# A change to a kernel

A Trainium2 kernel in Tile. Each change is traced through the code before it is run; then its result is given, and at the end why.

## The inputs

From the reference program:

~~~python
D_MODEL = 2048
BATCH = 1
SEQ = 256
DEPTH = 2
N_MIXERS = 4
HEAD_DIM = 128
N_SB_HEADS = D_MODEL // HEAD_DIM
N_FOX_HEADS = D_MODEL // HEAD_DIM
SWA_HEAD_DIM = 64
N_SWA_HEADS = D_MODEL // SWA_HEAD_DIM
N_SWA_KV_HEADS = N_SWA_HEADS // 8
WINDOW = 128
MLA_HEADS = D_MODEL // 128
Q_LORA = D_MODEL // 4
KV_LORA = D_MODEL // 8
QK_NOPE = 128
QK_ROPE = 64
V_HEAD = 128
ROPE_THETA = 10000.0
MEM_LEN = 256
MEM_HEADS = 4
MEM_HEAD_DIM = 128
D_FF = ((8 * D_MODEL // 3 + 255) // 256) * 256
CONV_WIDTH = 3
NUM_BUCKETS = 32
MAX_DISTANCE = 128
Q_BLOCK = 128
EPS = 1e-6
SB_W = N_SB_HEADS * HEAD_DIM
FOX_W = N_FOX_HEADS * HEAD_DIM
SWA_W = N_SWA_HEADS * SWA_HEAD_DIM
SWA_KV_W = N_SWA_KV_HEADS * SWA_HEAD_DIM
MLA_W = MLA_HEADS * V_HEAD
MEM_W = MEM_HEADS * MEM_HEAD_DIM
kernel_name = 'hybrid_interleaved_sb_fox_swa_mla'
~~~

The reference program's inputs, by name, type and shape:

~~~text
x: float32 [1, 256, 2048]
mem: float32 [1, 256, 2048]
positions: int32 [1, 256]
rel_bias: float32 [32, 32]
attn_norm: float32 [2, 2048]
mem_norm: float32 [2, 2048]
w_mem_kv: float32 [2, 2048, 1024]
ffn_norm: float32 [2, 2048]
ffn_w_up: float32 [2, 2048, 11264]
ffn_conv_w: float32 [2, 3, 11264]
ffn_conv_b: float32 [2, 11264]
ffn_w_down: float32 [2, 5632, 2048]
final_norm: float32 [2048]
sb_w_in: float32 [1, 2048, 6656]
sb_w_out: float32 [1, 2560, 2048]
fox_w_in: float32 [1, 2048, 6672]
fox_b_f: float32 [1, 16]
fox_w_out: float32 [1, 2560, 2048]
swa_w_in: float32 [0, 2048, 3072]
swa_sinks: float32 [0, 32]
swa_w_out: float32 [0, 2560, 2048]
mla_w_in: float32 [0, 2048, 1344]
mla_q_norm: float32 [0, 512]
mla_w_uq: float32 [0, 512, 3072]
mla_kv_norm: float32 [0, 256]
mla_w_ukv: float32 [0, 256, 4096]
mla_w_out: float32 [0, 2560, 2048]
~~~

## The kernel

This version passes the check below.

~~~python
from contextlib import ExitStack
import concourse.bass as bass
import concourse.tile as tile
from concourse import mybir
from concourse._compat import with_exitstack
from concourse.masks import make_identity
F32 = mybir.dt.float32
F32R = mybir.dt.float32r
BF16 = mybir.dt.bfloat16
AF = mybir.ActivationFunctionType
ALU = mybir.AluOpType
AX = mybir.AxisListType
P = 128
T = 256
HD = 128
MH = 4
EPS = 1e-6
SCALE = HD ** -0.5
NEG = -1e30
CW = 1024
def thirds(nf):
    a = (nf + 2) // 3
    b = (nf - a + 1) // 2
    return [a, b, nf - a - b]
class Trunk:
    def __init__(self, ctx, tc, a, out):
        self.tc, self.nc, self.a, self.out = tc, tc.nc, a, out
        self.KT = a["xT"].shape[1]
        self.NH = a["wq0"].shape[0]
        self.NF = a["wg0"].shape[0]
        pool = lambda n, b, **k: ctx.enter_context(tc.tile_pool(name=n, bufs=b, **k))
        self.cp = pool("const", 1)
        self.rawp = pool("raw", 5)
        self.whp = pool("wh", 3)
        self.wlp = pool("wl", 3)
        self.actp = pool("act", MH + max(self.NH, self.KT))
        self.vp = pool("v", 2)
        self.qkp = pool("qk", 2)
        self.tmp = pool("tmp", 8)
        self.smp = pool("soft", 3)
        self.sm = pool("small", 2)
        self.rp = pool("rp", 2)
        self.ps = pool("acc", 4, space=bass.MemoryType.PSUM)
        self.pm = pool("misc", 4, space=bass.MemoryType.PSUM)
        self.n = 0
    def nm(self, s):
        self.n += 1
        return f"{s}_{self.n}"
    def T_(self, n=384, dt=F32):
        return self.tmp.tile([P, 384], dt, tag="tmp", name=self.nm("t"))[:, :n]
    def bank(self, pool):
        tag = "acc" if pool is self.ps else "misc"
        return pool.tile([P, 512], F32, tag=tag, name=self.nm("ps"))
    def act_slot(self):
        return self.actp.tile([P, 2 * T], F32R, tag="act", name=self.nm("act"))
    def consts(self):
        nc, cp, a = self.nc, self.cp, self.a
        KT, NH = self.KT, self.NH
        def load(name, shape):
            t = cp.tile(shape, F32, tag=name, name=name)
            nc.scalar.dma_start(t, a[name])
            return t
        self.gains = load("gains", [P, 7, KT])
        self.cw = load("convw", [P, 2, 3, 2 * self.NF])
        self.cb = load("convb", [P, 2, 2 * self.NF])
        self.bf = load("bf", [P, NH])
        self.ident = cp.tile([P, P], F32, tag="ident", name="ident")
        make_identity(nc, self.ident)
        self.ones = cp.tile([P, P], F32, tag="ones", name="ones")
        nc.gpsimd.memset(self.ones, 1.0)
        self.mhalf = cp.tile([P, 2], F32, tag="mhalf", name="mhalf")
        nc.gpsimd.memset(self.mhalf, -0.5)
        self.identb = cp.tile([P, P], BF16, tag="identb", name="identb")
        nc.vector.tensor_copy(self.identb, self.ident)
        def tri(name, dt, op, inside, outside, cm, pat, base=0):
            t = self.T_(P)
            nc.gpsimd.memset(t, inside)
            nc.gpsimd.affine_select(out=t, in_=t, compare_op=op, fill=outside, base=base,
                                    pattern=[[pat, P]], channel_multiplier=cm)
            r = cp.tile([P, P], dt, tag=name, name=name)
            nc.vector.tensor_copy(r, t)
            return r
        self.negL = tri("negL", F32R, ALU.is_ge, -1.0, 0.0, 1, -1)
        self.mstrict = tri("mstrict", BF16, ALU.is_gt, 0.0, NEG, -1, 1)
        self.mcausal = tri("mcausal", BF16, ALU.is_ge, 0.0, NEG, 1, -1)
        self.U = tri("U", F32, ALU.is_ge, 1.0, 0.0, -1, 1)
        self.negones = cp.tile([P, P], F32R, tag="negones", name="negones")
        nc.vector.tensor_scalar(out=self.negones, in0=self.ones, scalar1=-1.0, scalar2=None, op0=ALU.mult)
        self.keep = cp.tile([P, 3, P], F32, tag="keep", name="keep")
        nc.gpsimd.memset(self.keep, 1.0)
        for b in (0, 2):
            nc.gpsimd.affine_select(out=self.keep[:, b, :], in_=self.keep[:, b, :], compare_op=ALU.is_gt,
                                    fill=0.0, base=0, pattern=[[1, P]], channel_multiplier=-1)
        self.sel = cp.tile([P, NH], BF16, tag="sel", name="sel")
        nc.gpsimd.memset(self.sel, 0.0)
        for b in (0, 32, 64):
            nc.gpsimd.affine_select(out=self.sel, in_=self.sel, compare_op=ALU.not_equal, fill=1.0,
                                    base=-b, pattern=[[-1, NH]], channel_multiplier=1)
    def stream(self, src):
        nc = self.nc
        n = src.shape[-1]
        raw = self.rawp.tile([P, CW], F32, tag="raw", name=self.nm("raw"))[:, :n]
        nc.sync.dma_start(raw, src)
        wh = self.whp.tile([P, CW], F32R, tag="wh", name=self.nm("wh"))[:, :n]
        wl = self.wlp.tile([P, CW], F32R, tag="wl", name=self.nm("wl"))[:, :n]
        nc.scalar.copy(wh, raw)
        nc.vector.tensor_tensor(out=wl, in0=raw, in1=wh.bitcast(F32), op=ALU.subtract)
        return wh, wl
    def mm(self, out, l, r, start=False, stop=False, **k):
        self.nc.tensor.matmul(out, l, r, start=start, stop=stop, **k)
    def mm3(self, out, lh, ll, rh, rl, start, stop, **k):
        self.mm(out, lh, rh, start, False, **k)
        self.mm(out, lh, rl, False, False, **k)
        self.mm(out, ll, rh, False, stop, **k)
    def colmm(self, ps, w, c0, acts, start, stop):
        wh, wl = w
        for i, x in enumerate(acts):
            s = slice((c0 + i) * P, (c0 + i + 1) * P)
            self.mm3(ps[:, :T], wh[:, s], wl[:, s], x[:, :T], x[:, T:],
                     start and i == 0, stop and i == len(acts) - 1)
    def col_job(self, src, acts):
        ps = self.bank(self.ps)
        per = CW // P
        for c in range(0, len(acts), per):
            part = acts[c:c + per]
            w = self.stream(src[:, c * P:(c + len(part)) * P])
            self.colmm(ps, w, 0, part, c == 0, c + per >= len(acts))
        return ps
    def row_job(self, src, acts):
        pss = [self.bank(self.ps) for _ in range(2)]
        for c in range(src.shape[0]):
            wh, wl = self.stream(src[c])
            for i in range(2):
                x = acts[2 * c + i]
                s = slice(i * 512, (i + 1) * 512)
                first = c == 0 and i == 0
                last = c == src.shape[0] - 1 and i == 1
                for b in range(2):
                    self.mm3(pss[b], x[:, b * P:(b + 1) * P], x[:, T + b * P:T + (b + 1) * P],
                             wh[:, s], wl[:, s], first, last)
        return pss
    def split(self, dst_h, dst_l, src):
        self.nc.scalar.copy(dst_h, src)
        self.nc.vector.tensor_tensor(out=dst_l, in0=src, in1=dst_h.bitcast(F32), op=ALU.subtract)
    def gain_split(self, dst, x, g):
        nc = self.nc
        nc.scalar.activation(dst[:, :T], x, AF.Copy, scale=g)
        nc.vector.scalar_tensor_tensor(out=dst[:, T:], in0=x, scalar=g, in1=dst[:, :T].bitcast(F32),
                                       op0=ALU.mult, op1=ALU.subtract)
    def add_square(self, ssq, x, first, pool=False):
        nc = self.nc
        sq = ssq if first else self.T_(T)
        if pool:
            nc.gpsimd.tensor_tensor(out=sq, in0=x, in1=x, op=ALU.mult)
        else:
            nc.scalar.activation(sq, x, AF.Square)
        if not first:
            eng = nc.gpsimd if pool else nc.vector
            eng.tensor_tensor(out=ssq, in0=ssq, in1=sq, op=ALU.add)
    def new_ssq(self):
        return self.rp.tile([P, T], F32, tag="ssq", name=self.nm("ssq"), bufs=1)
    def rnorm(self, ssq):
        nc = self.nc
        ps = self.bank(self.pm)
        for b in range(2):
            self.mm(ps[:, b:b + 1], ssq[:, b * P:(b + 1) * P], self.ones[:, 0:1], b == 0, b == 1,
                    skip_group_check=True)
        ms = self.sm.tile([P, 2], F32, tag="ms", name=self.nm("ms"))
        nc.vector.tensor_scalar(out=ms, in0=ps[:, 0:2], scalar1=1.0 / (self.KT * P), scalar2=EPS,
                                op0=ALU.mult, op1=ALU.add)
        rcol = self.sm.tile([P, 2], F32, tag="rcol", name=self.nm("rcol"))
        nc.gpsimd.tensor_tensor(out=rcol, in0=ms, in1=self.mhalf, op=ALU.pow)
        dg = self.T_(T)
        for b in range(2):
            nc.vector.tensor_scalar(out=dg[:, b * P:(b + 1) * P], in0=self.ident, scalar1=rcol[:, b:b + 1],
                                    scalar2=None, op0=ALU.mult)
        ps2 = self.bank(self.pm)
        self.mm(ps2[:, :T], self.ones, dg, True, True)
        rB = self.rp.tile([P, T], F32, tag="rB", name=self.nm("rB"))
        nc.scalar.copy(rB, ps2[:, :T])
        return rcol, rB
    def scaled_split(self, dst, ps, rB):
        t = self.T_(T)
        self.nc.vector.tensor_tensor(out=t, in0=ps[:, :T], in1=rB, op=ALU.mult)
        self.split(dst[:, :T], dst[:, T:], t)
    def row_split(self, dst, pss, rcol):
        nc = self.nc
        for b in range(2):
            s = rcol[:, b:b + 1]
            nc.scalar.activation(dst[:, b, 0], pss[b], AF.Copy, scale=s)
            nc.vector.scalar_tensor_tensor(out=dst[:, b, 1], in0=pss[b], scalar=s, in1=dst[:, b, 0].bitcast(F32),
                                           op0=ALU.mult, op1=ALU.subtract)
    def tri_values(self, v, hs, a_h, a_l):
        ps = self.bank(self.pm)
        self.mm3(ps[:, :T], v[:, 0, 0, hs], v[:, 0, 1, hs], a_h[:, :T], a_l[:, :T], True, True)
        self.mm3(ps[:, P:T], v[:, 1, 0, hs], v[:, 1, 1, hs], a_h[:, T:], a_l[:, T:], False, True,
                 skip_group_check=True)
        o = self.act_slot()
        self.split(o[:, :T], o[:, T:], ps[:, :T])
        return o
    def sb_head(self, q, k, v, hs):
        nc = self.nc
        z = self.bank(self.pm)
        self.mm3(z[:, :T], k[:, :P], k[:, T:T + P], q[:, :T], q[:, T:], True, True)
        self.mm3(z[:, T:384], k[:, P:T], k[:, T + P:], q[:, P:T], q[:, T + P:], False, True,
                 skip_group_check=True)
        zz = z[:, :384]
        e = self.T_()
        nc.scalar.activation(e, zz, AF.Abs)
        nc.scalar.activation(e, e, AF.Exp, scale=-1.0)
        nc.scalar.activation(e, e, AF.Ln, bias=1.0)
        sp = self.T_()
        nc.vector.scalar_tensor_tensor(out=sp, in0=zz, scalar=0.0, in1=e, op0=ALU.max, op1=ALU.add)
        nc.vector.tensor_tensor(out=sp, in0=sp, in1=self.keep.rearrange("p a b -> p (a b)"), op=ALU.mult)
        sh, sl = self.T_(dt=F32R), self.T_(dt=F32R)
        self.split(sh, sl, sp)
        kw = dict(stop=True, skip_group_check=True)
        for s in (sh, sl):
            self.mm(z[:, :T], self.negL, s[:, :T], **kw)
            self.mm(z[:, P:T], self.negones, s[:, T:], **kw)
            self.mm(z[:, T:384], self.negL, s[:, T:], **kw)
        self.mm(z[:, :P], self.identb, self.mstrict, **kw)
        self.mm(z[:, T:384], self.identb, self.mstrict, **kw)
        w = self.T_()
        nc.scalar.activation(w, zz, AF.Exp)
        ah, al = self.T_(dt=F32R), self.T_(dt=F32R)
        self.split(ah, al, w)
        return self.tri_values(v, hs, ah, al)
    def softmax(self, ps, parts):
        nc = self.nc
        w = self.smp.tile([P, 512], F32, tag="sm", name=self.nm("sm"))
        nmx = self.sm.tile([P, 2], F32, tag="nmx", name=self.nm("nmx"))
        den = self.sm.tile([P, 2], F32, tag="den", name=self.nm("den"))
        for i, s in enumerate(parts):
            nc.vector.tensor_reduce(out=nmx[:, i:i + 1], in_=ps[:, s], axis=AX.X, op=ALU.max, negate=True)
            nc.scalar.activation(w[:, s], ps[:, s], AF.Exp, bias=nmx[:, i:i + 1], accum_out=den[:, i:i + 1])
        rec = self.sm.tile([P, 2], F32, tag="rec", name=self.nm("rec"))
        nc.vector.reciprocal(rec, den)
        for i, s in enumerate(parts):
            nc.vector.tensor_scalar(out=w[:, s], in0=w[:, s], scalar1=rec[:, i:i + 1], scalar2=None, op0=ALU.mult)
        return w
    def fox_gates(self, xg, rcol):
        nc = self.nc
        KT, NH = self.KT, self.NH
        n = KT * NH
        raw = self.rawp.tile([P, CW], F32, tag="raw", name="wfraw")[:, :n].rearrange("p (k h) -> p k h", h=NH)
        nc.sync.dma_start(raw, self.a["wf"])
        wf = self.whp.tile([P, CW], F32R, tag="wh", name="wf")[:, :2 * n].rearrange("p (k a h) -> p k a h", a=2, h=NH)
        nc.scalar.copy(wf[:, :, 0, :], raw)
        nc.vector.tensor_tensor(out=wf[:, :, 1, :], in0=raw, in1=wf[:, :, 0, :].bitcast(F32),
                                op=ALU.subtract)
        ps = self.bank(self.pm)
        W = 2 * NH
        for k in range(KT):
            for b in range(2):
                self.mm(ps[:, b * W:(b + 1) * W], xg[k][:, b * P:(b + 1) * P],
                        wf[:, k].rearrange("p a h -> p (a h)"), k == 0 and b == 0, False, skip_group_check=True)
                self.mm(ps[:, b * W:b * W + NH], xg[k][:, T + b * P:T + (b + 1) * P], wf[:, k, 0, :],
                        False, k == KT - 1 and b == 1, skip_group_check=True)
        pv = ps[:, :2 * W].rearrange("p (b a h) -> p b a h", b=2, a=2)
        low = self.sm.tile([P, 2, NH], F32, tag="flow", name="flow")
        nc.scalar.copy(low, pv[:, :, 1, :])
        f = self.sm.tile([P, 2, NH], F32, tag="f", name="f")
        nc.vector.tensor_tensor(out=f, in0=pv[:, :, 0, :], in1=low, op=ALU.add)
        for b in range(2):
            nc.vector.scalar_tensor_tensor(out=f[:, b], in0=f[:, b], scalar=rcol[:, b:b + 1], in1=self.bf,
                                           op0=ALU.mult, op1=ALU.add)
        e = self.sm.tile([P, 2, NH], F32, tag="fe", name="fe")
        nc.scalar.activation(e, f, AF.Abs)
        nc.scalar.activation(e, e, AF.Exp, scale=-1.0)
        nc.scalar.activation(e, e, AF.Ln, bias=1.0)
        nc.vector.scalar_tensor_tensor(out=low, in0=f, scalar=0.0, in1=f, op0=ALU.max, op1=ALU.subtract)
        nc.vector.tensor_tensor(out=e, in0=e, in1=low, op=ALU.add)
        spf = self.T_(T).rearrange("p (b r) -> p b r", b=2)
        nc.gpsimd.memset(spf, 0.0)
        for r in (0, 32, 64):
            nc.vector.tensor_copy(spf[:, :, r:r + NH], e)
        ps = self.bank(self.pm)
        self.mm(ps[:, :P], spf[:, 0], self.U, True, True)
        self.mm(ps[:, P:T], spf[:, 0], self.ones, False, False, skip_group_check=True)
        self.mm(ps[:, P:T], spf[:, 1], self.U, False, True, skip_group_check=True)
        c = self.T_(T)
        nc.scalar.copy(c, ps[:, :T])
        parts = [self.tmp.tile([P, 2 * 384], BF16, tag="tmp", name=f"cpart{i}")[:, :T] for i in range(2)]
        self.c3 = self.cp.tile([P, T], BF16, tag="c3", name="c3")
        rest = self.T_(T)
        nc.vector.tensor_copy(parts[0], c)
        nc.vector.tensor_tensor(out=rest, in0=c, in1=parts[0], op=ALU.subtract)
        nc.vector.tensor_copy(parts[1], rest)
        nc.vector.tensor_tensor(out=self.c3, in0=rest, in1=parts[1], op=ALU.subtract)
        nc.vector.tensor_copy(self.c3[0:32], parts[0][0:32])
        nc.vector.tensor_copy(self.c3[32:64], parts[1][32:64])
        self.n3 = self.cp.tile([P, T], BF16, tag="n3", name="n3")
        nc.vector.tensor_scalar(out=self.n3, in0=self.c3, scalar1=-1.0, scalar2=None, op0=ALU.mult)
    def fox_head(self, q, k, v, hs, h):
        nc = self.nc
        s = self.bank(self.pm)
        kw = dict(stop=True, skip_group_check=True)
        q0 = slice(0, P)
        self.mm3(s[:, :T], q[:, P:T], q[:, T + P:], k[:, :T], k[:, T:], True, True)
        self.mm3(s[:, T:384], q[:, :P], q[:, T:T + P], k[:, :P], k[:, T:T + P], False, **kw)
        c3, n3, sel = self.c3, self.n3, self.sel[:, h:h + 1].to_broadcast([P, P])
        for j in range(2):
            self.mm(s[:, j * P:(j + 1) * P], n3[:, P:T], sel, **kw)
        self.mm(s[:, T:384], n3[:, q0], sel, **kw)
        self.mm(s[:, :T], sel, c3, **kw)
        self.mm(s[:, T:384], sel, c3[:, q0], **kw)
        self.mm(s[:, P:T], self.identb, self.mcausal, **kw)
        self.mm(s[:, T:384], self.identb, self.mcausal, **kw)
        w = self.softmax(s, [slice(0, T), slice(T, 384)])
        pt = self.bank(self.pm)
        for dst, src in ((0, 2), (1, 0), (2, 1)):
            nc.tensor.transpose(pt[:, dst * P:(dst + 1) * P], w[:, src * P:(src + 1) * P], self.ident)
        ph, pl = self.T_(dt=F32R), self.T_(dt=F32R)
        self.split(ph, pl, pt[:, :384])
        return self.tri_values(v, hs, ph, pl)
    def mem_head(self, q, h):
        nc = self.nc
        s = self.bank(self.pm)
        k = self.memk[h]
        for b in range(2):
            self.mm3(s[:, b * T:(b + 1) * T], q[:, b * P:(b + 1) * P], q[:, T + b * P:T + (b + 1) * P],
                     k[:, :T], k[:, T:], b == 0, True, skip_group_check=b == 1)
        w = self.softmax(s, [slice(0, T), slice(T, 512)])
        pt = self.bank(self.pm)
        for m in range(2):
            for b in range(2):
                nc.tensor.transpose(pt[:, m * T + b * P:m * T + (b + 1) * P],
                                    w[:, b * T + m * P:b * T + (m + 1) * P], self.ident)
        ph = self.smp.tile([P, 512], F32R, tag="sm", name=self.nm("ph"))
        pl = self.smp.tile([P, 512], F32R, tag="sm", name=self.nm("pl"))
        self.split(ph, pl, pt)
        ps = self.bank(self.pm)
        hs = slice(h * HD, (h + 1) * HD)
        for m in range(2):
            self.mm3(ps[:, :T], self.memv[:, m, 0, hs], self.memv[:, m, 1, hs],
                     ph[:, m * T:(m + 1) * T], pl[:, m * T:(m + 1) * T], m == 0, m == 1)
        o = self.act_slot()
        self.split(o[:, :T], o[:, T:], ps[:, :T])
        return o
    def mem_kv(self, l):
        nc, a, KT = self.nc, self.a, self.KT
        xm = []
        ssq = None
        if l == 0:
            ssq = self.new_ssq()
        for k in range(KT):
            if k % 4 == 0:
                raw = self.rawp.tile([P, CW], F32, tag="raw", name=self.nm("raw"))
                nc.sync.dma_start(raw, a["memT"][:, k:k + 4, :].rearrange("p a t -> p (a t)"))
            src = raw[:, (k % 4) * T:(k % 4 + 1) * T]
            t = self.act_slot()
            self.gain_split(t, src, self.gains[:, 2 + l, k:k + 1])
            if l == 0:
                self.add_square(ssq, src, k == 0, pool=True)
            xm.append(t)
        if l == 0:
            rcol, rB = self.rnorm(ssq)
            self.mrcol = self.cp.tile([P, 2], F32, tag="mrcol", name="mrcol")
            self.mrB = self.cp.tile([P, T], F32, tag="mrB", name="mrB")
            nc.vector.tensor_copy(self.mrcol, rcol)
            nc.vector.tensor_copy(self.mrB, rB)
        self.memk = []
        for h in range(MH):
            ps = self.col_job(a[f"wmk{l}"][h], xm)
            t = self.cp.tile([P, 2 * T], F32R, tag=f"memk{h}", name=self.nm("memk"))
            self.scaled_split(t, ps, self.mrB)
            self.memk.append(t)
        pss = self.row_job(a[f"wmv{l}"], xm)
        self.memv = self.cp.tile([P, 2, 2, 512], F32R, tag="memv", name=self.nm("memv"))
        self.row_split(self.memv, pss, self.mrcol)
    def mixer(self, l, ssq):
        nc, a = self.nc, self.a
        xg = self.xg
        os_, om = [], []
        for g in range(self.NH // 4):
            pss = self.row_job(a[f"wv{l}"][g], xg)
            if g == 0:
                rcol, rB = self.rnorm(ssq)
                rBs = self.rp.tile([P, T], F32, tag="rBs", name=self.nm("rBs"), bufs=1)
                nc.vector.tensor_scalar(out=rBs, in0=rB, scalar1=SCALE, scalar2=None, op0=ALU.mult)
                if l == 1:
                    self.fox_gates(xg, rcol)
            v = self.vp.tile([P, 2, 2, 512], F32R, tag="v", name=self.nm("v"))
            self.row_split(v, pss, rcol)
            for i in range(4):
                h = 4 * g + i
                hs = slice(i * HD, (i + 1) * HD)
                q = self.qkp.tile([P, 2 * T], F32R, tag="q", name=self.nm("q"))
                k = self.qkp.tile([P, 2 * T], F32R, tag="k", name=self.nm("k"))
                self.scaled_split(q, self.col_job(a[f"wq{l}"][h], xg), rBs)
                self.scaled_split(k, self.col_job(a[f"wk{l}"][h], xg), rB)
                os_.append(self.sb_head(q, k, v, hs) if l == 0 else self.fox_head(q, k, v, hs, h))
            if g == 0:
                self.mem_kv(l)
            if g == min(1, self.NH // 4 - 1):
                for h in range(MH):
                    q = self.qkp.tile([P, 2 * T], F32R, tag="q", name=self.nm("q"))
                    self.scaled_split(q, self.col_job(a[f"wqm{l}"][h], xg), rBs)
                    om.append(self.mem_head(q, h))
        return os_, om
    def project(self, parts, done):
        nc = self.nc
        for n0 in range(0, self.KT, 4):
            pss = [self.bank(self.ps) for _ in range(4)]
            for i, (src, per, acts) in enumerate(parts):
                for j in range(0, 4, per):
                    w = self.stream(src(n0 + j))
                    for m in range(per):
                        self.colmm(pss[j + m], w, m * len(acts), acts, i == 0, i == len(parts) - 1)
                        if i == len(parts) - 1:
                            x = self.x[:, n0 + j + m]
                            nc.vector.tensor_tensor(out=x, in0=pss[j + m][:, :T], in1=x, op=ALU.add)
                            done(n0 + j + m)
    def next_norm(self, g):
        ssq = self.new_ssq()
        def done(n):
            self.gain_split(self.xg[n], self.x[:, n], self.gains[:, g, n:n + 1])
            self.add_square(ssq, self.x[:, n], n == 0)
        return ssq, done
    def final_norm(self):
        ssq = self.new_ssq()
        def done(n):
            self.add_square(ssq, self.x[:, n], n == 0)
        return ssq, done
    def ffn_conv(self, ps, rB, l, j):
        nc = self.nc
        u, c = self.T_(T), self.T_(T)
        nc.vector.tensor_tensor(out=u, in0=ps[:, :T], in1=rB, op=ALU.mult)
        w = lambda t: self.cw[:, l, t, j:j + 1]
        nc.scalar.activation(c, u, AF.Identity, scale=w(2), bias=self.cb[:, l, j:j + 1])
        nc.vector.scalar_tensor_tensor(out=c[:, 1:], in0=u[:, :T - 1], scalar=w(1), in1=c[:, 1:],
                                       op0=ALU.mult, op1=ALU.add)
        nc.vector.scalar_tensor_tensor(out=c[:, 2:], in0=u[:, :T - 2], scalar=w(0), in1=c[:, 2:],
                                       op0=ALU.mult, op1=ALU.add)
        return c
    def ffn_up(self, l, j, rn):
        nc, a = self.nc, self.a
        pg = self.col_job(a[f"wg{l}"][j], self.xg)
        if not rn:
            rn.append(self.rnorm(self.ffn_ssq)[1])
        rB = rn[0]
        s = self.ffn_conv(pg, rB, l, j)
        nc.scalar.activation(s, s, AF.Silu)
        pv = self.col_job(a[f"wu{l}"][j], self.xg)
        c = self.ffn_conv(pv, rB, l, self.NF + j)
        nc.vector.tensor_tensor(out=c, in0=c, in1=s, op=ALU.mult)
        h = self.act_slot()
        self.split(h[:, :T], h[:, T:], c)
        return h
    def ffn(self, l, done):
        a = self.a
        rn, hid = [], []
        lo = 0
        for t, n in enumerate(thirds(self.NF)):
            end = min(lo + n + 2, self.NF)
            while len(hid) < end:
                hid.append(self.ffn_up(l, len(hid), rn))
            acts = hid[lo:lo + n]
            c = min((n + 1) // 2, CW // P)
            src = a[f"wd{l}{t}"]
            self.project([(lambda m: src[m][:, :c * P], 1, acts[:c]),
                          (lambda m: src[m][:, c * P:], 1, acts[c:])],
                         done if t == 2 else (lambda m: None))
            lo += n
    def run(self):
        nc, a, KT = self.nc, self.a, self.KT
        self.x = self.cp.tile([P, KT, T], F32, tag="x", name="x")
        self.xgbuf = self.cp.tile([P, KT, 2 * T], F32R, tag="xg", name="xg")
        self.xg = [self.xgbuf[:, k] for k in range(KT)]
        self.consts()
        ssq = self.new_ssq()
        for k in range(0, KT, 4):
            nc.sync.dma_start(self.x[:, k:k + 4], a["xT"][:, k:k + 4])
        for k in range(KT):
            self.gain_split(self.xg[k], self.x[:, k], self.gains[:, 0, k:k + 1])
        for k in range(KT):
            self.add_square(ssq, self.x[:, k], k == 0, pool=True)
        half = min(8, self.NH)
        for l in range(2):
            os_, om = self.mixer(l, ssq)
            self.ffn_ssq, done = self.next_norm(4 + l)
            wo, wom = a[f"wo{l}"], a[f"wom{l}"]
            parts = [(lambda n: wo[n][:, :half * P], 1, os_[:half]),
                     (lambda n: wom[n // 2], 2, om)]
            if self.NH > half:
                parts.append((lambda n: wo[n][:, half * P:], 1, os_[half:]))
            self.project(parts, done)
            ssq, done = self.next_norm(1) if l == 0 else self.final_norm()
            self.ffn(l, done)
        _, rB = self.rnorm(ssq)
        for n0 in range(0, KT, 4):
            for n in range(n0, n0 + 4):
                nc.vector.scalar_tensor_tensor(out=self.x[:, n], in0=self.x[:, n], scalar=self.gains[:, 6, n:n + 1],
                                               in1=rB, op0=ALU.mult, op1=ALU.mult)
            nc.sync.dma_start(self.out[:, n0:n0 + 4], self.x[:, n0:n0 + 4])
@with_exitstack
def trunk_kernel(ctx, tc, arrays, out):
    Trunk(ctx, tc, arrays, out).run()
def pack(i):
    import numpy as np
    f = {k: np.asarray(v) for k, v in i.items()}
    D = f["x"].shape[-1]
    KT = D // P
    NH = D // HD
    FF = f["ffn_w_down"].shape[1]
    NF = FF // P
    MW = MH * HD
    def cols(w):
        K, N = w.shape
        return np.ascontiguousarray(w.reshape(K // P, P, N // P, P).transpose(2, 1, 0, 3)).reshape(N // P, P, K)
    def rows(w):
        K, N = w.shape
        t = w.reshape(K // (2 * P), 2, P, N // 512, 512).transpose(3, 0, 2, 1, 4)
        return np.ascontiguousarray(t).reshape(N // 512, K // (2 * P), P, 1024)
    def act(x):
        return np.ascontiguousarray(x[0].T.reshape(KT, P, T).transpose(1, 0, 2))
    def vec(g):
        return g.reshape(g.shape[:-1] + (-1, P))
    o = {"xT": act(f["x"]), "memT": act(f["mem"])}
    g = np.concatenate([f["attn_norm"], f["mem_norm"], f["ffn_norm"], f["final_norm"][None]])
    o["gains"] = np.ascontiguousarray(vec(g).transpose(2, 0, 1))
    o["convw"] = np.ascontiguousarray(vec(f["ffn_conv_w"]).transpose(3, 0, 1, 2))
    o["convb"] = np.ascontiguousarray(vec(f["ffn_conv_b"]).transpose(2, 0, 1))
    o["bf"] = np.ascontiguousarray(np.broadcast_to(f["fox_b_f"], (P, NH)))
    fox = f["fox_w_in"][0]
    o["wf"] = np.ascontiguousarray(fox[:, 3 * D:3 * D + NH].reshape(KT, P, NH).transpose(1, 0, 2))
    for l, (w, wo, qm) in enumerate(((f["sb_w_in"][0], f["sb_w_out"][0], 3 * D),
                                     (fox, f["fox_w_out"][0], 3 * D + NH))):
        o[f"wq{l}"] = cols(w[:, :D])
        o[f"wk{l}"] = cols(w[:, D:2 * D])
        o[f"wv{l}"] = rows(w[:, 2 * D:3 * D])
        o[f"wqm{l}"] = cols(w[:, qm:qm + MW])
        kv = f["w_mem_kv"][l]
        o[f"wmk{l}"] = cols(kv[:, :MW])
        o[f"wmv{l}"] = rows(kv[:, MW:])[0]
        o[f"wo{l}"] = cols(wo[:D])
        m = cols(wo[D:])
        o[f"wom{l}"] = np.ascontiguousarray(m.reshape(KT // 2, 2, P, MW).transpose(0, 2, 1, 3)).reshape(KT // 2, P, 2 * MW)
        up = f["ffn_w_up"][l]
        o[f"wg{l}"] = cols(up[:, :FF])
        o[f"wu{l}"] = cols(up[:, FF:])
        lo = 0
        for t, n in enumerate(thirds(NF)):
            o[f"wd{l}{t}"] = cols(f["ffn_w_down"][l][lo * P:(lo + n) * P])
            lo += n
    return o
def kernel(**inputs):
    import numpy as np
    import concourse.bacc as bacc
    from concourse.bass_utils import run_bass_kernel_spmd
    arrays = pack(inputs)
    nc = bacc.Bacc("TRN2", target_bir_lowering=False, num_devices=1)
    aps = {k: nc.dram_tensor(f"in_{k}", v.shape, mybir.dt.from_np(v.dtype), kind="ExternalInput").ap()
           for k, v in arrays.items()}
    shape = arrays["xT"].shape
    out = nc.dram_tensor("out_y", shape, F32, kind="ExternalOutput").ap()
    with tile.TileContext(nc) as tc:
        trunk_kernel(tc, aps, out)
    r = run_bass_kernel_spmd(nc, [{f"in_{k}": v for k, v in arrays.items()}], core_ids=[0])
    y = r.results[0]["out_y"]
    KT = shape[1]
    return np.ascontiguousarray(y.transpose(1, 0, 2).reshape(KT * P, T).T)[None]
~~~

## The check

Each version is built for the chip and then run in the instruction-level simulator with its race detector on. The run must end, and the outputs must be finite and agree with the reference within bounds. A version can fail by a data race, a semaphore race, a deadlock, NaN or inf, wrong values, a read of memory that it has not written, or a refusal by the build. The simulator fills memory that was never written with NaN and refuses most reads of bytes that still belong to an earlier tile. Tile gives a tile its slot at its first write; tiles of one tag take their slots in the order in which the code first writes them, while other ready work may be reordered; a deadlock over slots is found when the kernel is built.

## Change 1, to the kernel above

~~~diff
--- before.py
+++ after.py
@@ -43,6 +43,9 @@
         self.ps = pool("acc", 4, space=bass.MemoryType.PSUM)
         self.pm = pool("misc", 4, space=bass.MemoryType.PSUM)
         self.n = 0
+        self.last = None
+        self.bg = []
+        self.gates = False
     def nm(self, s):
         self.n += 1
         return f"{s}_{self.n}"
@@ -106,8 +109,32 @@
         nc.scalar.copy(wh, raw)
         nc.vector.tensor_tensor(out=wl, in0=raw, in1=wh.bitcast(F32), op=ALU.subtract)
         return wh, wl
+    def pin(self, ins):
+        if self.last is not None:
+            self.tc.add_manual_dep(ins.ins, self.last,
+                                   mybir.DependencyInfo(mybir.DependencyClass.NoSync, mybir.DependencyReason.DATA),
+                                   reason="order")
+        self.last = ins.ins.name
     def mm(self, out, l, r, start=False, stop=False, **k):
-        self.nc.tensor.matmul(out, l, r, start=start, stop=stop, **k)
+        self.pin(self.nc.tensor.matmul(out, l, r, start=start, stop=stop, **k))
+    def transpose(self, out, x):
+        self.pin(self.nc.tensor.transpose(out, x, self.ident))
+    def spawn(self, gen, delay=0):
+        self.bg.append([delay, gen])
+    def tick(self):
+        for job in list(self.bg):
+            job[0] -= 1
+            if job[0] < 0:
+                try:
+                    job[0] += next(job[1])
+                except StopIteration:
+                    self.bg.remove(job)
+    def need(self, res, n):
+        while len(res) < n:
+            self.tick()
+    def drain(self):
+        while self.bg:
+            self.tick()
     def mm3(self, out, lh, ll, rh, rl, start, stop, **k):
         self.mm(out, lh, rh, start, False, **k)
         self.mm(out, lh, rl, False, False, **k)
@@ -118,6 +145,7 @@
             s = slice((c0 + i) * P, (c0 + i + 1) * P)
             self.mm3(ps[:, :T], wh[:, s], wl[:, s], x[:, :T], x[:, T:],
                      start and i == 0, stop and i == len(acts) - 1)
+        self.tick()
     def col_job(self, src, acts):
         ps = self.bank(self.ps)
         per = CW // P
@@ -138,6 +166,7 @@
                 for b in range(2):
                     self.mm3(pss[b], x[:, b * P:(b + 1) * P], x[:, T + b * P:T + (b + 1) * P],
                              wh[:, s], wl[:, s], first, last)
+            self.tick()
         return pss
     def split(self, dst_h, dst_l, src):
         self.nc.scalar.copy(dst_h, src)
@@ -159,7 +188,7 @@
             eng.tensor_tensor(out=ssq, in0=ssq, in1=sq, op=ALU.add)
     def new_ssq(self):
         return self.rp.tile([P, T], F32, tag="ssq", name=self.nm("ssq"), bufs=1)
-    def rnorm(self, ssq):
+    def rnorm(self, ssq, res, scaled=False):
         nc = self.nc
         ps = self.bank(self.pm)
         for b in range(2):
@@ -174,11 +203,16 @@
         for b in range(2):
             nc.vector.tensor_scalar(out=dg[:, b * P:(b + 1) * P], in0=self.ident, scalar1=rcol[:, b:b + 1],
                                     scalar2=None, op0=ALU.mult)
+        yield 0
         ps2 = self.bank(self.pm)
         self.mm(ps2[:, :T], self.ones, dg, True, True)
         rB = self.rp.tile([P, T], F32, tag="rB", name=self.nm("rB"))
         nc.scalar.copy(rB, ps2[:, :T])
-        return rcol, rB
+        res.extend([rcol, rB])
+        if scaled:
+            rBs = self.rp.tile([P, T], F32, tag="rBs", name=self.nm("rBs"), bufs=1)
+            nc.vector.tensor_scalar(out=rBs, in0=rB, scalar1=SCALE, scalar2=None, op0=ALU.mult)
+            res.append(rBs)
     def scaled_split(self, dst, ps, rB):
         t = self.T_(T)
         self.nc.vector.tensor_tensor(out=t, in0=ps[:, :T], in1=rB, op=ALU.mult)
@@ -190,15 +224,13 @@
             nc.scalar.activation(dst[:, b, 0], pss[b], AF.Copy, scale=s)
             nc.vector.scalar_tensor_tensor(out=dst[:, b, 1], in0=pss[b], scalar=s, in1=dst[:, b, 0].bitcast(F32),
                                            op0=ALU.mult, op1=ALU.subtract)
-    def tri_values(self, v, hs, a_h, a_l):
+    def tri_values(self, v, hs, a_h, a_l, o):
         ps = self.bank(self.pm)
         self.mm3(ps[:, :T], v[:, 0, 0, hs], v[:, 0, 1, hs], a_h[:, :T], a_l[:, :T], True, True)
         self.mm3(ps[:, P:T], v[:, 1, 0, hs], v[:, 1, 1, hs], a_h[:, T:], a_l[:, T:], False, True,
                  skip_group_check=True)
-        o = self.act_slot()
         self.split(o[:, :T], o[:, T:], ps[:, :T])
-        return o
-    def sb_head(self, q, k, v, hs):
+    def sb_head(self, q, k, v, hs, o):
         nc = self.nc
         z = self.bank(self.pm)
         self.mm3(z[:, :T], k[:, :P], k[:, T:T + P], q[:, :T], q[:, T:], True, True)
@@ -214,6 +246,7 @@
         nc.vector.tensor_tensor(out=sp, in0=sp, in1=self.keep.rearrange("p a b -> p (a b)"), op=ALU.mult)
         sh, sl = self.T_(dt=F32R), self.T_(dt=F32R)
         self.split(sh, sl, sp)
+        yield 2
         kw = dict(stop=True, skip_group_check=True)
         for s in (sh, sl):
             self.mm(z[:, :T], self.negL, s[:, :T], **kw)
@@ -225,7 +258,8 @@
         nc.scalar.activation(w, zz, AF.Exp)
         ah, al = self.T_(dt=F32R), self.T_(dt=F32R)
         self.split(ah, al, w)
-        return self.tri_values(v, hs, ah, al)
+        yield 1
+        self.tri_values(v, hs, ah, al, o)
     def softmax(self, ps, parts):
         nc = self.nc
         w = self.smp.tile([P, 512], F32, tag="sm", name=self.nm("sm"))
@@ -251,6 +285,7 @@
                                 op=ALU.subtract)
         ps = self.bank(self.pm)
         W = 2 * NH
+        yield 0
         for k in range(KT):
             for b in range(2):
                 self.mm(ps[:, b * W:(b + 1) * W], xg[k][:, b * P:(b + 1) * P],
@@ -275,6 +310,7 @@
         nc.gpsimd.memset(spf, 0.0)
         for r in (0, 32, 64):
             nc.vector.tensor_copy(spf[:, :, r:r + NH], e)
+        yield 1
         ps = self.bank(self.pm)
         self.mm(ps[:, :P], spf[:, 0], self.U, True, True)
         self.mm(ps[:, P:T], spf[:, 0], self.ones, False, False, skip_group_check=True)
@@ -292,8 +328,11 @@
         nc.vector.tensor_copy(self.c3[32:64], parts[1][32:64])
         self.n3 = self.cp.tile([P, T], BF16, tag="n3", name="n3")
         nc.vector.tensor_scalar(out=self.n3, in0=self.c3, scalar1=-1.0, scalar2=None, op0=ALU.mult)
-    def fox_head(self, q, k, v, hs, h):
-        nc = self.nc
+        self.gates = True
+    def fox_head(self, q, k, v, hs, h, o):
+        nc = self.nc
+        while not self.gates:
+            yield 0
         s = self.bank(self.pm)
         kw = dict(stop=True, skip_group_check=True)
         q0 = slice(0, P)
@@ -308,13 +347,15 @@
         self.mm(s[:, P:T], self.identb, self.mcausal, **kw)
         self.mm(s[:, T:384], self.identb, self.mcausal, **kw)
         w = self.softmax(s, [slice(0, T), slice(T, 384)])
+        yield 2
         pt = self.bank(self.pm)
         for dst, src in ((0, 2), (1, 0), (2, 1)):
-            nc.tensor.transpose(pt[:, dst * P:(dst + 1) * P], w[:, src * P:(src + 1) * P], self.ident)
+            self.transpose(pt[:, dst * P:(dst + 1) * P], w[:, src * P:(src + 1) * P])
         ph, pl = self.T_(dt=F32R), self.T_(dt=F32R)
         self.split(ph, pl, pt[:, :384])
-        return self.tri_values(v, hs, ph, pl)
-    def mem_head(self, q, h):
+        yield 1
+        self.tri_values(v, hs, ph, pl, o)
+    def mem_head(self, q, h, o):
         nc = self.nc
         s = self.bank(self.pm)
         k = self.memk[h]
@@ -322,25 +363,23 @@
             self.mm3(s[:, b * T:(b + 1) * T], q[:, b * P:(b + 1) * P], q[:, T + b * P:T + (b + 1) * P],
                      k[:, :T], k[:, T:], b == 0, True, skip_group_check=b == 1)
         w = self.softmax(s, [slice(0, T), slice(T, 512)])
+        yield 2
         pt = self.bank(self.pm)
         for m in range(2):
             for b in range(2):
-                nc.tensor.transpose(pt[:, m * T + b * P:m * T + (b + 1) * P],
-                                    w[:, b * T + m * P:b * T + (m + 1) * P], self.ident)
+                self.transpose(pt[:, m * T + b * P:m * T + (b + 1) * P], w[:, b * T + m * P:b * T + (m + 1) * P])
         ph = self.smp.tile([P, 512], F32R, tag="sm", name=self.nm("ph"))
         pl = self.smp.tile([P, 512], F32R, tag="sm", name=self.nm("pl"))
         self.split(ph, pl, pt)
+        yield 1
         ps = self.bank(self.pm)
         hs = slice(h * HD, (h + 1) * HD)
         for m in range(2):
             self.mm3(ps[:, :T], self.memv[:, m, 0, hs], self.memv[:, m, 1, hs],
                      ph[:, m * T:(m + 1) * T], pl[:, m * T:(m + 1) * T], m == 0, m == 1)
-        o = self.act_slot()
         self.split(o[:, :T], o[:, T:], ps[:, :T])
-        return o
-    def mem_kv(self, l):
+    def mem_load(self, l, xm):
         nc, a, KT = self.nc, self.a, self.KT
-        xm = []
         ssq = None
         if l == 0:
             ssq = self.new_ssq()
@@ -354,12 +393,21 @@
             if l == 0:
                 self.add_square(ssq, src, k == 0, pool=True)
             xm.append(t)
+            if k % 2:
+                yield 0
         if l == 0:
-            rcol, rB = self.rnorm(ssq)
+            res = []
+            yield from self.rnorm(ssq, res)
+            rcol, rB = res
             self.mrcol = self.cp.tile([P, 2], F32, tag="mrcol", name="mrcol")
             self.mrB = self.cp.tile([P, T], F32, tag="mrB", name="mrB")
             nc.vector.tensor_copy(self.mrcol, rcol)
             nc.vector.tensor_copy(self.mrB, rB)
+        xm.append(None)
+    def mem_kv(self, l, xm):
+        a = self.a
+        self.need(xm, self.KT + 1)
+        xm = xm[:self.KT]
         self.memk = []
         for h in range(MH):
             ps = self.col_job(a[f"wmk{l}"][h], xm)
@@ -370,17 +418,16 @@
         self.memv = self.cp.tile([P, 2, 2, 512], F32R, tag="memv", name=self.nm("memv"))
         self.row_split(self.memv, pss, self.mrcol)
     def mixer(self, l, ssq):
-        nc, a = self.nc, self.a
-        xg = self.xg
-        os_, om = [], []
+        a, xg = self.a, self.xg
+        os_, om, xm, res = [], [], [], []
+        self.spawn(self.rnorm(ssq, res, True))
+        self.spawn(self.mem_load(l, xm), 3)
         for g in range(self.NH // 4):
             pss = self.row_job(a[f"wv{l}"][g], xg)
-            if g == 0:
-                rcol, rB = self.rnorm(ssq)
-                rBs = self.rp.tile([P, T], F32, tag="rBs", name=self.nm("rBs"), bufs=1)
-                nc.vector.tensor_scalar(out=rBs, in0=rB, scalar1=SCALE, scalar2=None, op0=ALU.mult)
-                if l == 1:
-                    self.fox_gates(xg, rcol)
+            self.need(res, 3)
+            rcol, rB, rBs = res
+            if l == 1 and g == 0:
+                self.spawn(self.fox_gates(xg, rcol))
             v = self.vp.tile([P, 2, 2, 512], F32R, tag="v", name=self.nm("v"))
             self.row_split(v, pss, rcol)
             for i in range(4):
@@ -390,20 +437,26 @@
                 k = self.qkp.tile([P, 2 * T], F32R, tag="k", name=self.nm("k"))
                 self.scaled_split(q, self.col_job(a[f"wq{l}"][h], xg), rBs)
                 self.scaled_split(k, self.col_job(a[f"wk{l}"][h], xg), rB)
-                os_.append(self.sb_head(q, k, v, hs) if l == 0 else self.fox_head(q, k, v, hs, h))
+                o = self.act_slot()
+                os_.append(o)
+                self.spawn(self.sb_head(q, k, v, hs, o) if l == 0 else self.fox_head(q, k, v, hs, h, o))
             if g == 0:
-                self.mem_kv(l)
+                self.mem_kv(l, xm)
             if g == min(1, self.NH // 4 - 1):
                 for h in range(MH):
                     q = self.qkp.tile([P, 2 * T], F32R, tag="q", name=self.nm("q"))
                     self.scaled_split(q, self.col_job(a[f"wqm{l}"][h], xg), rBs)
-                    om.append(self.mem_head(q, h))
+                    o = self.act_slot()
+                    om.append(o)
+                    self.spawn(self.mem_head(q, h, o))
         return os_, om
     def project(self, parts, done):
         nc = self.nc
         for n0 in range(0, self.KT, 4):
             pss = [self.bank(self.ps) for _ in range(4)]
             for i, (src, per, acts) in enumerate(parts):
+                if i == len(parts) - 1:
+                    self.drain()
                 for j in range(0, 4, per):
                     w = self.stream(src(n0 + j))
                     for m in range(per):
@@ -437,9 +490,8 @@
     def ffn_up(self, l, j, rn):
         nc, a = self.nc, self.a
         pg = self.col_job(a[f"wg{l}"][j], self.xg)
-        if not rn:
-            rn.append(self.rnorm(self.ffn_ssq)[1])
-        rB = rn[0]
+        self.need(rn, 2)
+        rB = rn[1]
         s = self.ffn_conv(pg, rB, l, j)
         nc.scalar.activation(s, s, AF.Silu)
         pv = self.col_job(a[f"wu{l}"][j], self.xg)
@@ -451,6 +503,7 @@
     def ffn(self, l, done):
         a = self.a
         rn, hid = [], []
+        self.spawn(self.rnorm(self.ffn_ssq, rn))
         lo = 0
         for t, n in enumerate(thirds(self.NF)):
             end = min(lo + n + 2, self.NF)
@@ -470,8 +523,8 @@
         self.xg = [self.xgbuf[:, k] for k in range(KT)]
         self.consts()
         ssq = self.new_ssq()
-        for k in range(0, KT, 4):
-            nc.sync.dma_start(self.x[:, k:k + 4], a["xT"][:, k:k + 4])
+        for k in range(0, KT, 2):
+            nc.sync.dma_start(self.x[:, k:k + 2], a["xT"][:, k:k + 2])
         for k in range(KT):
             self.gain_split(self.xg[k], self.x[:, k], self.gains[:, 0, k:k + 1])
         for k in range(KT):
@@ -488,7 +541,10 @@
             self.project(parts, done)
             ssq, done = self.next_norm(1) if l == 0 else self.final_norm()
             self.ffn(l, done)
-        _, rB = self.rnorm(ssq)
+        res = []
+        self.spawn(self.rnorm(ssq, res))
+        self.drain()
+        rB = res[1]
         for n0 in range(0, KT, 4):
             for n in range(n0, n0 + 4):
                 nc.vector.scalar_tensor_tensor(out=self.x[:, n], in0=self.x[:, n], scalar=self.gains[:, 6, n:n + 1],
~~~

### Trace

1. The diff, hunk by hunk.
- `__init__`: adds `last`, `bg`, `gates`. No memory.
- `pin`, `mm`, `transpose`: a NoSync edge from each TensorE instruction to the one before it.
- `spawn`, `tick`, `need`, `drain`: a list of `[delay, generator]` jobs.
- `colmm`, `row_job`: one `tick` per call or per `c`.
- `rnorm`: a generator with one yield. It fills `res`, optionally with `rBs`.
- `tri_values`, `sb_head`, `fox_head`, `mem_head`: take `o` from the caller, with yields between stages (tags `tmp`, `sm`, `misc`, `act`).
- `fox_gates`: two yields, then `self.gates = True`.
- `mem_kv`: split into `mem_load` (tags `raw`, `act`, `ssq`) and the rest.
- `mixer`, `project`, `ffn`, `ffn_up`, `run`: spawn, need and drain. The x load is now two k-tiles per DMA.

2. Pin direction. `add_manual_dep(ins.ins, self.last, ...)` gives the new instruction as the from side and the older name as the target. The target always exists already, so the edges form a simple chain in trace order. All are on TensorE, where the Trainium skill's TensorE page states that MATMULs start and complete in program order. Data waits still come from Tile's access tracking. The remaining question is whether trace order can be met with the slots available.

3. Tick arithmetic. A new job has 0: the first tick makes it -1 and it runs. `yield 2` leaves 1, so it skips one tick and runs on the third. `yield 1` leaves 0, so it runs on the fourth. `yield 0` stays negative and runs on every tick. No generator calls `colmm` or `row_job`, so `tick` never re-enters a running generator. The loop walks a copy of `bg`, so `remove` is harmless.

4. Layer 0 start. `row_job` has 8 trips. Tick 1: `rnorm` reads `ssq`. Tick 2: it fills `res` with three entries. `mem_load` has delay 3: 2, 1, 0, then runs at tick 4. Could its `new_ssq()` (bufs=1) overwrite the main sum? The reading matmuls were traced at tick 1, so the slot is released before the write at tick 4. `need(res, 3)` returns at once after trip 8.

5. `mem_load` yields after each odd k: 16 tiles over ticks 4 to 11, `rnorm` at ticks 12 and 13, then `xm.append(None)`. Its `raw` spans two segments, one of 5 slots, while a foreground stream needs one at a time. `need(xm, KT + 1)` waits for 17 entries, so `mrB` and `mrcol` are written before `scaled_split` and `row_split` read them. In layer 1 there is no norm and the layer 0 copies stay in use.

6. `act` has 4 + 16 = 20 slots. At group 0: 16 `xm`, then heads 0 to 3, first written in `tri_values`. Head 3 is spawned just before `mem_kv` and its `o` is written at the fourth tick inside it, making exactly 20. Head 4 writes after `mem_kv`'s `row_job`, the last reader of `xm`. The end of the mixer has 16 + 4 = 20. NF is 44, thirds are 15, 15, 14, so hidden tiles peak at 17, all written after attention's project. Layer 1's `xm` come after the last FFN matmuls in trace order. The demand is met with none spare.

7. Head period. Each head has two `col_job`s of 2 ticks, 4 ticks in all. Within a group, head h runs stages at ticks 1, 3 and 4 of head h+1's period, so there two ordinary heads never overlap. `q` and `k` are read only at tick 1, before the next `q` is written after tick 2. `v` of group g is last read at tick 4 of the next `row_job`, with its successor written after tick 8.

8. `tmp` has 8 slots. Held over yields are `sh`, `sl` or `ah`, `al` or `ph`, `pl`, plus one `t` of `scaled_split`. The gates hold `spf`, then `c`, two parts and `rest`: 5. Layer 0's memory squares and `dg` are at most two more beside a stage that starts at tick 13. A head's first stage peaks at four. The budget holds.

9. `sm` has 3 slots and memory heads come every 2 ticks. Tick 1: A writes `w`. Tick 3: A transposes, writes `ph` and `pl`, and B then writes its `w`. Can B's `w` find a slot? A's `w` was last read by the transposes, earlier in the chain, so A.ph, A.pl, B.w make 3. Tick 4: A's value matmuls free two. Tick 5: B.ph and B.pl take those, and C.w takes B.w's slot. A fox head in front of the first memory head holds only one `w`. The cycle that was suspected does not form.

10. PSUM. Foreground work uses `acc` (4 in `project`, 2 or 1 otherwise), background only `misc`. A bank held over a yield is `z`; `pt`, `ps` and the norm banks open and finish inside a segment. `fox_gates` calls `bank` before its yield but first writes after it. The Trainium skill's PSUM page says `first_mm` clears bits only in the bank written, so a background start=True cannot disturb an open `acc` group or `z`.

11. Gates. Spawned before head 0's `q`, they run at ticks 1, 2 and 3; head 0 is spawned after tick 4, so `c3` and `n3` are written before use. `wf` holds one of 3 `wh` slots over a single stream. Its matmuls read `xg`, which is rewritten only in a later project.

12. Late readers. `memk` and `memv` are looked up lazily; memory head D runs in group 2's `row_job`, the same layer. Head 15 is spawned as the mixer ends. `project` reads `os_[:8]`, then `om`, both written by trace time; before `os_[8:]` stands `self.drain()`. The first part alone gives 4 ticks, and head 15's `o` is complete.

13. FFN and end. `rn` gets `[rcol, rB]`; `need(rn, 2)` follows two ticks of the first `col_job`, and `rn[1]` is `rB`. The final norm is spawned, drained and read as `res[1]`. `rB` (2 slots) holds main and memory norms at most; `rBs` (1) is rewritten only in layer 1, after its last layer 0 use. x loads cover k = 0, 2, ..., 14, all 16 tiles. New operands have unchanged dtypes and engines, and names such as `nc` remain defined where used.

14. Weighing. No fault was found on any traced place. The riskiest new access is head 15's delayed write of `o` against `project`'s read, closed by `self.drain()` before the last part; next is the exactly full `act` tag, closed by `mem_kv` finishing before head 4 writes. The forecast is a pass, with residual risk in slot scheduling under the pinned chain.

Verdict before the run: it passes the check (chance of passing: 88 in 100).

### Result

The version passed the check.

## Why change 1 passed

A near version deadlocked:

~~~text
DeadlockException: Deadlock detected!
Tile mssq_333 (needed by I-339, InstTensorTensor from kernel.py::183) is waiting for a slot of tag 'rBs' of pool 'rp' (bufs=1); all of that tag's slots are held by rBs_35_295.
Tile t_75_467 (needed by I-468, InstTensorTensor from kernel.py::183) is waiting for a slot of tag 'tmp' of pool 'tmp' (bufs=8); all of that tag's slots are held by t_45_343, t_50_367, t_52_373, t_58_399, t_60_405, t_65_429, t_67_435, t_73_461.
Tile wh_138_796 (needed by I-798, InstTensorCopy from kernel.py::109) is waiting for a slot of tag 'wh' of pool 'wh' (bufs=3); all of that tag's slots are held by wh_117_661, wh_127_717, wh_132_752.
[cut]
~~~

From that version to this one:

~~~diff
--- before.py
+++ after.py
@@ -383,5 +383,5 @@
         ssq = None
         if l == 0:
-            ssq = self.rp.tile([P, T], F32, tag="rBs", name="mssq", bufs=1)
+            ssq = self.new_ssq()
         for k in range(KT):
             if k % 4 == 0:
~~~

The easiest place to break is the one-slot buffer for the memory sum in `mem_load`. `ssq = self.new_ssq()` uses tag `ssq`. The main sum under that tag is read at tick 1 of `rnorm`, and the memory sum is first written at tick 4, so the slot can come free.

The near version used tag `rBs`, also `bufs=1`. `rBs` is written at tick 2 and read by `scaled_split(q, ..., rBs)` for every head and memory head of the layer. The message says `mssq_333`, needed by I-339, waits for a slot held by `rBs_35_295`. I-339 is likely the first `add_square`, where `sq = ssq`.

By the code, the memory norm's matmuls come at tick 12. `pin` puts them ahead of the `q` matmuls of heads 1 to 15, whose results the remaining readers of `rBs` need. Those readers wait for TensorE, TensorE waits for the memory sum, and the sum waits for `rBs`. Even without the pin, the memory heads' `q` in group 1 read `rBs` after `mem_kv` has used `mrB`. The full `tmp` and `wh` tags in the message are likely consequences.

The rule comes from the message and the stated slot behaviour: a tile takes its slot at first write, only after the old holder is released. The build stopped, so that version gives no program.

On a chip. No chip run of this version is shown, and a pass in the simulator leaves that open.

The trace in hindsight. The forecast was right. Step 4 decided it: the main sum's readers stand at tick 1 and the memory sum's first write at tick 4. It asked about an overwrite where the danger is a wait for a slot, but the order it recounted closes both.

Step 7 is false in "v of group g is last read at tick 4 of the next `row_job`". For group 0 that fourth tick falls in the second memory-key `col_job`, for group 1 in the second memory-query `col_job`, and for group 3 in the first part of `project`. Only group 2 fits. The two `v` slots still suffice.

The pass settles, for the build and the simulator, the pin direction in step 2 and the slot budgets of steps 6, 8 and 9.

To carry over. When background work is interleaved with a pinned TensorE order, check for each one-slot tag that every reader of the old tile can finish without anything that depends on the new tile.
